# A change to a kernel

A Trainium2 kernel in raw Bass. Each change is traced through the code before it is run; then its result is given, and at the end why.

## The inputs

From the reference program:

~~~python
D_MODEL = 1024
BATCH = 1
SEQ = 256
DEPTH = 1
MEM_LEN = 256
MOBA_HEADS = 8
MOBA_HEAD_DIM = 64
MOBA_BLOCK = 256
MOBA_TOPK = 3
MOBA_Q_CHUNK = 32
RET_HEADS = 4
RET_QK_DIM = 128
RET_V_DIM = 128
RET_CHUNK = 128
ROPE_BASE = 10000.0
MEM_HEADS = 4
MEM_HEAD_DIM = 128
REL_BUCKETS = 32
REL_MAX_DIST = 2048
D_FF = 2816
CONV_WIDTH = 3
EPS = 1e-6
NEG_INF = -1e30
MOBA_W = MOBA_HEADS * MOBA_HEAD_DIM
RET_QK_W = RET_HEADS * RET_QK_DIM
RET_V_W = RET_HEADS * RET_V_DIM
MEM_W = MEM_HEADS * MEM_HEAD_DIM
IN_SIZES = (MOBA_W, MOBA_W, MOBA_W, RET_QK_W, RET_QK_W, RET_V_W, RET_V_W, MEM_W, D_MODEL, D_MODEL, D_MODEL)
IN_SPLIT_AT = tuple(int(s) for s in np.cumsum(IN_SIZES)[:-1])
D_IN = int(sum(IN_SIZES))
DEPTH_2 = 2
CHUNK = 64
RMS_EPS = 1e-6
M_HEADS = 4
M_HEAD_DIM = D_MODEL // 4
M_WIDTH = M_HEADS * M_HEAD_DIM
CONV_K = 4
P_GROUPS = 4
P_WINDOWS = (2, 4, 8, 16)
P_GROUP_DIM = D_MODEL // 4
P_WIDTH = P_GROUPS * P_GROUP_DIM
A_OUT_IN = M_WIDTH + P_WIDTH
C_HEADS = 8
def setup_inputs(seed=0):
    out = dict(first_inputs(seed))
    for name, value in second_inputs(seed + 1).items():
        if name != "x":
            out[name + "_2"] = value
    return out
def setup_inputs(seed=0):
    import zlib
    import numpy as np
    out = dict(_drawn_inputs(seed))
    spreads = {}
    factors = {'g_mix': 2.688,
     'ret_gn_gain': 5.795,
     'g_mem': 8.0,
     'g_ffn': 2.864,
     'conv_b': 2.73,
     'a_conv_b_2': 4.038,
     'a_head_norm_g_2': 7.662,
     'a_skip_2': 8.0,
     'c_norm_g_2': 8.0,
     'c_q_norm_g_2': 8.0,
     'c_kv_norm_g_2': 8.0,
     'c_qn_g_2': 8.0,
     'c_kn_g_2': 8.0}
    for name, (base, spread) in spreads.items():
        noise = np.random.default_rng([zlib.crc32(name.encode()), seed]).standard_normal(out[name].shape)
        drawn = base * np.exp(spread * noise) if base else spread * noise
        out[name] = jnp.asarray(drawn.astype(out[name].dtype))
    for name, factor in factors.items():
        out[name] = (out[name] * factor).astype(out[name].dtype)
    return out
~~~

## The kernel

This version passes the check below. Parts that the changes do not touch are left out, as marked.

~~~python
from contextlib import ExitStack
import numpy as np
import concourse.bass as bass
from concourse import mybir
F32 = mybir.dt.float32
F32R = mybir.dt.float32r
I32 = mybir.dt.int32
ALU = mybir.AluOpType
ACT = mybir.ActivationFunctionType
AX = mybir.AxisListType.X
P = 128
D = 1024
S = 256
T = S // P
KB = D // P
PIECE = 2048
RING = 3
# ... lines 18 to 36 left out
    at, first, chunks = 0, {}, []
# ... lines 38 to 77 left out
NPAR = _n
# ... lines 79 to 83 left out
HALF = {"mix": 0, "ml": 1, "mla": 2}
# ... lines 85 to 91 left out
Z0 = p0("cz")
# ... lines 93 to 107 left out
def program(nc, ins, out):
    ctx = ExitStack()
    with ctx:
        def sb(name, shape, dt=F32):
            return ctx.enter_context(nc.sbuf_tensor(name, shape, dt))
        def sem(name):
            return ctx.enter_context(nc.semaphore(name))
# ... lines 115 to 121 left out
        raw = sb("raw", [P, RING, PIECE])
        whi = sb("whi", [P, RING, PIECE], F32R)
        wlo = sb("wlo", [P, RING, PIECE], F32R)
# ... lines 125 to 169 left out
        par = sb("par", [P, NPAR])
        half = sb("half", [P, 20])
# ... lines 172 to 176 left out
        hs = sb("hs", [P, 4, T, 2])
# ... lines 178 to 187 left out
        wglo = sb("wglo", [P, KB, 8], F32R)
# ... lines 189 to 200 left out
        s_piece = [sem(f"piece_loaded{i}") for i in range(RING)]
        s_hi = sem("hi_ready")
        s_lo = sem("lo_ready")
        s_mm = sem("piece_multiplied")
        s_part = sem("chunk_in_piece_multiplied")
        s_emptied = {"act": sem("chunk_emptied_by_act"), "dve": sem("chunk_emptied_by_dve"),
                     "res": sem("residual_added")}
        s_res = s_emptied["res"]
        s_kt, s_hg, s_diag, s_rm, s_rrow, s_tap, s_tapx, s_zd = (sem(n) for n in (
            "first_tokens_multiplied", "final_gain_applied", "diagonal_ready", "row_multiplied", "row_tile_ready",
            "conv_taps_done", "xm_taps_done", "gated_by_tanh"))
        s_act = sem("act_own_order")
        s_dve = sem("dve_own_order")
        s_pool = sem("pool_own_order")
        s_x, s_par, s_mem, s_c1, s_c2, s_gfin, s_pos, s_rel = (sem(n) for n in (
            "x_loaded", "params_loaded", "mem_loaded", "consts1_loaded", "consts2_loaded",
            "gfin_loaded", "positions_loaded", "rel_loaded"))
# ... lines 218 to 223 stand in the diff
            "rel_rows", "rel_lhs", "rel_rows_copied", "bias_loaded"))
        s_rbd = [sem(f"rel_rows_stored{i}") for i in range(2)]
        s_jt, s_jte, s_js, s_jse, s_jx, s_jp, s_jpe, s_jo, s_jn = (sem(n) for n in (
            "head_turned", "head_turned_copied", "head_scored", "scores_biased", "probs_ready",
            "probs_turned", "probs_turned_copied", "head_weighed", "head_done"))
        s_rot, s_ident, s_half = sem("rotated"), sem("ident_loaded"), sem("halves_ready")
        s_tanh, s_cv, s_gelu, s_h, s_hhi, s_hlo = (sem(n) for n in (
            "tanh_ready", "conv_last_tap", "gelu_ready", "ffn_hidden", "ffn_hidden_hi", "ffn_hidden_lo"))
        s_conv, s_fhi = sem("conv_ready"), sem("form_hi_ready")
        s_gh, s_gl, s_gm, s_gg, s_gt, s_gr, s_gx, s_gct, s_gcol = (sem(n) for n in (
            "gate_weights_hi", "gate_weights_lo", "gates_multiplied", "gates_scaled", "gates_shifted",
            "gate_rows", "gate_rows_act", "gate_cols_turned", "gate_cols"))
        s_xmlo, s_silu, s_xclo, s_mixm, s_mixhi, s_mixlo, s_yb, s_ybhi, s_yblo = (sem(n) for n in (
            "xm_lo", "xc_tanh", "xc_lo", "pool_mixed", "mix_hi", "mix_lo", "yb_ready", "yb_hi", "yb_lo"))
        s_mo, s_mw, s_mx, s_mp, s_mden, s_mss, s_mn, s_mt, s_mya, s_myhi, s_mylo = (sem(n) for n in (
            "ml_scored", "ml_w", "ml_exp", "ml_probs", "ml_denominator", "ml_squares", "ml_normed", "ml_turned",
            "ya_ready", "ya_hi", "ya_lo"))
        s_sin, s_ang = sem("sines_ready"), sem("angles_ready")
        s_csq, s_csqr, s_cpe, s_crk, s_ckpe, s_ckn = (sem(n) for n in (
            "mla_squared", "mla_squares_read", "mla_pe_ready", "mla_k_rstd", "mla_k_pe_ready", "mla_k_scaled"))
        s_rs = sem("rstd_ready")
        s_ot, s_ohi, s_olo, s_cz, s_co, s_out = (sem(n) for n in (
            "mla_o_turned", "mla_o_hi", "mla_o_lo", "mla_z_multiplied", "mla_out_multiplied", "out_ready"))
        s_lpt = sem("mla_pe_turned")
        s_lt, s_ltq, s_ltp, s_ls, s_lse, s_lx, s_lp, s_lpe, s_lo_, s_ln = (sem(n) for n in (
            "mla_turned", "mla_qk_copied", "mla_pe_copied", "mla_scored", "mla_biased", "mla_probs",
            "mla_probs_turned", "mla_probs_copied", "mla_weighed", "mla_done"))
        s_gat = sem("gate_weights_loaded")
        s_rc = sem("rotary_loaded")
        s_zero = sem("zeros_ready")
        s_hm = sem("ml_h_gated")
        s_mskip = sem("ml_skip_scaled")
        s_memset = sem("memset")
        s_store = sem("out_stored")
# ... lines 258 to 262 left out
        def wait_chunk(eng, c):
            _, _, piece, part = CHUNKS[c]
            if part is None:
                eng.wait_ge(s_mm, piece + 1)
# ... lines 267 to 271 left out
        def bank(c, t=0):
            return G[2 * (c % 2) + t]
# ... lines 274 to 290 left out
        def turn_source(name, t, kb):
# ... lines 292 to 297 left out
            if name in ("ya", "yr", "ym"):
                return tok[:, {"ya": 0, "yr": 3, "ym": 7}[name], t, c]
            return tok[:, 10 + kb // 4, t, (kb % 4) * P:(kb % 4) * P + P]
# ... lines 301 to 312 left out
            if name == "zp" and n == 2:
                return (2, 3)
            return (n,) if 0 <= n < (3 if name == "zp" else count) else ()
        def rs_col(name, t):
            n = 2 * SUMS.index(name) + t
            return rstd[:, n:n + 1]
# ... lines 319 to 335 stand in the diff
                for j in range(RING):
                    sp.wait_ge(s_lo, r * RING + (j + 1 - RING))
                    sp.dma_start(raw[:, j, :], ins["weights"][bass.ds(r * RING + j, 1)]
                                 .rearrange("a p n -> p (a n)")).then_inc(s_piece[j], 16)
            for p in range(rounds * RING, NPIECES):
                sp.wait_ge(s_lo, p - RING + 1)
                sp.dma_start(raw[:, p % RING, :], ins["weights"][p]).then_inc(s_piece[p % RING], 16)
            for t in range(T):
                for h in range(2):
                    sp.wait_ge(s_out, 2 * t + h + 1)
                    sp.dma_start(out[t * P:t * P + P, h * 512:h * 512 + 512],
                                 xres[:, t, h * 512:h * 512 + 512]).then_inc(s_store, 16)
            sp.wait_ge(s_store, 64)
        @block.tensor
        def _(pe):
            mm = nc.tensor.matmul
            def passes(o, xh, xl, wh, wl, start, stop):
                mm(o, xh, wh, start=start, stop=False)
                mm(o, xh, wl, start=False, stop=False)
                return mm(o, xl, wh, start=False, stop=stop)
# ... lines 356 to 359 left out
            def piece_ready(p):
                pe.wait_ge(s_lo, p + 1)
            def tokens_piece(p, xh, xl, kbs, banks, width, first, last, mid=None):
                r = p % RING
                for t in range(T):
                    ts = slice(t * P, t * P + P)
                    for j, kb in enumerate(kbs):
                        ws = slice(j * width, (j + 1) * width)
# ... lines 368 to 373 left out
            def channels_block(r, xh, xl, kbs, off, stride, o):
                for j, kb in enumerate(kbs):
                    ws = slice(off + j * stride, off + j * stride + P)
# ... lines 377 to 379 left out
            def turn(name, which, ts=(0, 1)):
                base, n, kbs = fills(name)
                for i in which:
# ... lines 383 to 392 left out
                    if name == "ym":
                        pe.wait_ge(s_jn, job("mem", MEM_H - 1) + 1)
# ... lines 395 to 418 left out
            def crossed_piece(p, name, i_, width, mid=None):
# ... lines 420 to 423 left out
                for t in range(T):
                    ts = slice(t * P, t * P + P)
                    for j in range(4):
                        kb = 4 * (i_ // 2) + j
                        ws = slice(j * width, j * width + width)
# ... lines 429 to 435 left out
            def k_major(p, name, i_, h, t, src, first, last):
                ts = slice(t * P, t * P + P)
                for j, (xh, xl, kb) in enumerate(src):
                    ws = slice(j * D + h * 512, j * D + h * 512 + 512)
# ... lines 440 to 451 left out
            def last_two(p, name, i_):
# ... lines 453 to 461 left out
                i.then_inc(s_mm, 1)
                turn("ml" if name == "down" else "mla", (0, 1))
                for t in range(T):
                    i = k_major(p + 1, name, i_ + 1, 1, t, b, False, True)
                    i.then_inc(*((s_kt, 1) if t == 0 else (s_mm, 1)))
            def first_two_up(p):
# ... lines 468 to 480 left out
                for n in range(2):
# ... lines 482 to 485 left out
                    i.then_inc(s_mm, 1)
            def half_block(p, n, b, kb):
                r = (p + n) % RING
                ws = slice(b * P + kb * 2 * P, b * P + kb * 2 * P + P)
# ... lines 490 to 733 left out
            def z_unit(e):
# ... lines 735 to 741 left out
                ts = slice(t * P, t * P + P)
                for j in range(4):
                    kb = 4 * (i_ % 2) + j
                    ws = slice(j * 512, j * 512 + 512)
                    i = passes(bank(c, t)[:, :], x0hi[:, kb, ts], x0lo[:, kb, ts], whi[:, p % RING, ws],
                               wlo[:, p % RING, ws], kb == 0, kb == KB - 1)
                if t == 1:
                    i.then_inc(s_mm, 1)
            def out_unit(e):
# ... lines 751 to 757 left out
                ts = slice(t * P, t * P + P)
                for h in range(2):
                    for j in range(2):
                        kb = 2 * i_ + j
                        ws = slice(j * D + h * 512, j * D + h * 512 + 512)
                        i = passes(out_bank(t, h)[:, :], ohi[:, kb, ts], olo[:, kb, ts], whi[:, p % RING, ws],
                                   wlo[:, p % RING, ws], kb == 0, kb == KB - 1)
                    if i_ == 3:
                        i.then_inc(s_co, 1)
                if t == 1 and i_ < 3:
                    i.then_inc(s_mm, 1)
            def mla_tail():
                z_unit(-2)
                z_unit(-1)
                for e in range(14):
# ... lines 773 to 780 left out
                    if e < MLA_H:
                        mla_turn(e)
                    if e < 2:
                        mla_pe_turn(2 * e)
                        mla_pe_turn(2 * e + 1)
                    if e < 6:
# ... lines 787 to 805 stand in the diff
                head_prob_turn(p)
                head_score(p)
                head_turn(p)
                ml_step(p)
                for name, which in turn_steps(p):
                    turn(name, which)
# ... lines 812 to 822 left out
                    if p == p0(name) + 1:
                        turn(of, (2, 3))
                    if p == p0(name) + 2:
                        pe.wait_ge(s_tlo, fills(of)[0] + 4)
                for name, of in (("ukv", "ckv"), ("uq", "cq")):
                    if p == p0(name):
# ... lines 829 to 836 stand in the diff
                name = [n for n, *_ in PHASES if p0(n) <= p][-1]
                i_ = p - p0(name)
                r = p % RING
                if name in CROSSED:
                    mid = {p0("wout") + 3: lambda: turn("ffn", (0, 1)),
                           p0("cu") + 3: lambda: turn("ckv", (0,))}.get(p)
# ... lines 843 to 849 left out
                elif name in ("memkv", "qkv", "z", "om"):
                    xh, xl = (x1hi, x1lo) if name == "memkv" else (x0hi, x0lo)
# ... lines 852 to 854 left out
                    i = tokens_piece(p, xh, xl, range(4 * (i_ % 2), 4 * (i_ % 2) + 4),
                                     (bank(c, 0), bank(c, 1)), 512, i_ % 2 == 0, i_ % 2 == 1)
                elif name == "br":
# ... lines 858 to 861 left out
                    xh, xl = (x0hi, x0lo) if i_ >= 4 else (x1hi, x1lo)
                    kb0 = 0 if i_ // 2 == 0 else 4
                    i = tokens_piece(p, xh, xl, range(kb0, kb0 + 4), (bank(c, 0), bank(c, 1)), 512,
# ... lines 865 to 896 left out
                elif name == "wv":
                    pe.wait_ge(s_xmlo, 4)
                    for pair in range(2):
                        c = c0(name) + pair
                        chunk_free(pe, c - 2)
                        for t in range(T):
                            for h in (2 * pair, 2 * pair + 1):
                                for j in range(2):
                                    ws = slice(h * 512 + j * S, h * 512 + j * S + S)
                                    o = bank(c, t)[:, (h % 2) * S:(h % 2) * S + S]
                                    ts = slice(t * P, t * P + P)
# ... lines 908 to 911 left out
                elif name == "uq":
                    c = c0(name) + i_
                    chunk_free(pe, c - 2)
                    for t in range(T):
                        ts = slice(t * P, t * P + P)
                        for j in range(3):
                            ws = slice(j * 512, j * 512 + 512)
                            i = passes(bank(c, t)[:, :], cqhi[:, 2 + j, ts], cqlo[:, 2 + j, ts],
                                       whi[:, r, ws], wlo[:, r, ws], j == 0, j == 2)
                elif name == "ukv":
                    for n in range(2):
                        c = c0(name) + 2 * i_ + n
                        chunk_free(pe, c - 2)
                        for t in range(T):
                            ts = slice(t * P, t * P + P)
                            for j in range(2):
                                ws = slice(j * D + n * 512, j * D + n * 512 + 512)
# ... lines 929 to 932 left out
                i.then_inc(s_mm, 1)
            mla_tail()
        @block.scalar
        def _(act):
# ... lines 937 to 941 left out
            def split(p):
                if p >= NPIECES:
                    return
                act.wait_ge(s_piece[p % RING], 16 * (p // RING + 1))
                if p >= RING:
                    act.wait_ge(s_mm, p - RING + 1)
                nc.scalar.copy(whi[:, p % RING, :], raw[:, p % RING, :]).then_inc(s_hi, 1)
            def squares(name):
                n = SUMS.index(name)
                if name == "mem":
                    act.wait_ge(s_mem, 16)
# ... lines 953 to 979 left out
            def row_copy(n):
                act.wait_ge(s_rm, n)
                nc.scalar.copy(rrow[:, :], A[0][:, 0:S]).then_inc(s_rrow, 1)
            def boundary(p):
# ... lines 984 to 1010 left out
                if p == p0("xp") + 1:
                    turn_hi("ml", (2, 3))
                    split(p + 2)
# ... lines 1014 to 1018 left out
                if p == p0("cu") - 1:
                    turn_hi("mla", (0, 1))
                    split(p + 2)
                    square("mla", 1, 0)
                if p == p0("cu"):
                    square("mla", 1, 1)
                    split(p + 2)
                if p == p0("cu") + 1:
                    turn_hi("mla", (2, 3))
                    split(p + 2)
# ... lines 1029 to 1033 left out
            def input_hi(name, pairs):
                src, hi, col = (memt, x1hi, "g_mem") if name == "mem" else (xt, x0hi, "g_mix")
                for i in pairs:
                    if name == "mem":
                        act.wait_ge(s_memt[i // 2], 16)
                    else:
                        act.wait_ge(s_xt, 16)
# ... lines 1041 to 1050 stand in the diff
                act.wait_ge(s_mm, FREE[name])
                for i in which:
                    if i == 2 and name in FREE_2:
                        act.wait_ge(s_mm, FREE_2[name])
                    act.wait_ge(s_turn, base + i + 1)
                    b, m = turn_bank(name, i), min(2, kbs - 2 * i)
                    if isinstance(gain(name, 0), float):
                        last = nc.scalar.activation(
                            hi[:, d0 + 2 * i:d0 + 2 * i + 2, :].rearrange("p k s -> p (k s)"), b[:, :],
                            ACT.Copy, scale=gain(name, 0))
                    else:
                        for j in range(m):
                            last = nc.scalar.activation(hi[:, d0 + 2 * i + j, :], b[:, j * S:j * S + S],
                                                        ACT.Copy, scale=gain(name, 2 * i + j))
                    last.then_inc(s_thi, 1)
            def rel_copy(h):
# ... lines 1067 to 1069 left out
                nc.scalar.copy(brows[:, h % 2, :], A[3][:, 0:TRI]).then_inc(s_rbs, 1)
            def head_act(p):
                if head_at(p - 2) and head_at(p - 2)[0] != "ret":
                    j = job(*head_at(p - 2))
                    n = SMAX.index(j)
                    w = len((0, 1, 2, 3) if JOBS[j][0] == "mem" else (0, 1, 2)) * P
                    act.wait_ge(s_jp, n + 1)
                    nc.scalar.copy(prob_t[:, n % 2, 0:w], A[2][:, 0:w]).then_inc(s_jpe, 1)
# ... lines 1078 to 1088 left out
            def ml_act(p):
                e = p - ML0
                if 0 <= e < ML_H:
# ... lines 1092 to 1094 left out
                    nc.scalar.activation(w[:, S:TRI], w[:, S:TRI], ACT.Exp,
                                         bias=gcol[:, 0, 1, e:e + 1], scale=1.0).then_inc(s_mx, 1)
# ... lines 1097 to 1106 left out
                for h in {3: (0,), 4: (1,), 5: (2, 3)}.get(e, ()):
                    act.wait_ge(s_mya, h + 1)
                    act.wait_ge(s_mm, p0("aout"))
                    nc.scalar.activation(x1hi[:, 2 * h:2 * h + 2, :], xc[:, 2 * h:2 * h + 2, :],
                                         ACT.Copy, scale=0.5).then_inc(s_myhi, 1)
            def xc_act(p):
                i = p - p0("xm") - 2
                if 0 <= i < 4:
# ... lines 1115 to 1117 left out
                    nc.scalar.activation(prob_t[:, i % 2, :],
                                         xc[:, 2 * i:2 * i + 2, :].rearrange("p k s -> p (k s)"),
                                         ACT.Tanh, scale=0.5).then_inc(s_conv, 1)
                i = p - p0("xm") - 3
                if 0 <= i < 4:
                    act.wait_ge(s_silu, i + 1)
                    if i == 0:
                        act.wait_ge(s_mm, p0("xm"))
                    nc.scalar.activation(x1hi[:, 2 * i:2 * i + 2, :], xc[:, 2 * i:2 * i + 2, :],
                                         ACT.Copy, scale=0.5).then_inc(s_fhi, 1)
            def gates_act(p):
# ... lines 1129 to 1134 left out
                if q == 8:
                    act.wait_ge(s_gr, 2)
                    nc.scalar.activation(rows[0:4, 3, :], rows[0:4, 3, :], ACT.Exp, scale=-1.0).then_inc(s_gx, 1)
# ... lines 1138 to 1159 left out
            def k_scale(h):
# ... lines 1161 to 1163 left out
                for t in range(T):
                    i = nc.scalar.activation(kn_c[:, t, h, :], kn_c[:, t, h, :], ACT.Copy,
                                             scale=rqk[:, 1, t, h:h + 1])
                i.then_inc(s_ckn, 1)
            def z_tanh(n):
                act.wait_ge(s_csqr, 3)
                act.wait_ge(s_mm, Z0 + 2 * n + 2)
# ... lines 1171 to 1174 left out
            def mla_o_hi(h):
                act.wait_ge(s_ot, h + 1)
                if h == 0:
                    act.wait_ge(s_mm, Z0)
                nc.scalar.activation(ohi[:, h, :], A[0][:, 0:S], ACT.Copy, scale=0.5).then_inc(s_ohi, 1)
            def mla_tail():
# ... lines 1181 to 1184 left out
                for e in range(14):
# ... lines 1186 to 1189 left out
                    if 2 <= e < MLA_H + 2:
                        act.wait_ge(s_lp, e - 1)
                        nc.scalar.copy(prob_t[:, e % 2, 0:TRI], A[2][:, 0:TRI]).then_inc(s_lpe, 1)
# ... lines 1193 to 1202 left out
                    if e < 2:
                        for k in (2 * e, 2 * e + 1):
                            act.wait_ge(s_lpt, k + 1)
                            nc.scalar.copy(pe_q[:, k, :], A[3 - k % 2][:, :]).then_inc(s_ltp, 1)
                    k_scale(e + 2)
            def empty(p, late):
                for c, (owner, number, end, part) in enumerate(CHUNKS):
# ... lines 1210 to 1221 left out
                    if name in ("memkv", "qkv", "z"):
                        slot = {"memkv": (8, 9), "qkv": range(8), "z": (10, 11, 12, 13, 1, 2)}[name][n]
                        if (name, n) == ("qkv", GR):
                            for t in range(T):
                                i = nc.scalar.activation(tok[:, 11, t, :], bank(c, t)[:, :], ACT.Tanh,
                                                         scale=hrstd[:, HALF["mix"], t:t + 1])
                            i.then_inc(s_tanh, 1)
                            continue
                        if n == 0 and name != "z":
                            act.wait_ge(s_rs, RS[{"memkv": "mem", "qkv": "mix"}[name]])
# ... lines 1232 to 1237 left out
                        for t in range(T):
                            if name == "z":
                                done = nc.scalar.activation(tok[:, slot, t, :], bank(c, t)[:, :], ACT.Tanh,
                                                            scale=hrstd[:, HALF["mix"], t:t + 1])
                            else:
                                done = nc.scalar.activation(tok[:, slot, t, :], bank(c, t)[:, :], ACT.Copy,
                                                            scale=rs_col("mem" if name == "memkv" else "mix", t))
# ... lines 1245 to 1261 left out
                    elif name in ("zp", "zm"):
# ... lines 1263 to 1265 left out
                        nc.scalar.activation(dst[:, n % 2, :],
                                             z[:, 2 * n:2 * n + 2, :].rearrange("p k s -> p (k s)"),
                                             ACT.Tanh, scale=0.5).then_inc(s_tanh, 1)
# ... lines 1269 to 1274 left out
                    elif name == "om":
                        if n == 0:
                            act.wait_ge(s_yblo, 4)
                        for t in range(T):
                            done = nc.scalar.activation(om[:, t, n * 512:n * 512 + 512], bank(c, t)[:, :],
                                                        ACT.Tanh, scale=hrstd[:, HALF["ml"], t:t + 1])
                    elif name == "wv":
                        for t in range(T):
                            done = nc.scalar.copy(v_ml[:, t, n * 512:n * 512 + 512], bank(c, t)[:, :])
                    elif name in ("wq", "wk"):
                        dst = (q_ml if name == "wq" else k_ml)[:, 2 * n:2 * n + 2, :]
                        if name == "wq" and n == 0:
                            act.wait_ge(s_mm, p0("wv") + 1)
                        done = nc.scalar.activation(dst.rearrange("p k s -> p (k s)"), bank(c)[:, :],
                                                    ACT.Copy, scale=1.0 if name == "wq" else 1.0 / 16)
                    elif name == "cu":
# ... lines 1291 to 1293 left out
                        for t in range(T):
                            done = nc.scalar.activation(cu[:, t, a:a + CUW[n]], bank(c, t)[:, 0:CUW[n]],
                                                        ACT.Copy, scale=rs_col("mla", t))
                    elif name == "uq":
# ... lines 1298 to 1300 left out
                        for t in range(T):
                            done = nc.scalar.activation(dst[:, t].rearrange("p h d -> p (h d)"), bank(c, t)[:, :],
                                                        ACT.Copy, scale=rs_col("cq", t))
                    elif name == "ukv":
                        if n == 0:
                            act.wait_ge(s_rs, RS["ckv"])
                        dst = (kn_c, kn_c, v_c, v_c)[n][:, :, 4 * (n % 2):4 * (n % 2) + 4, :]
                        for t in range(T):
                            done = nc.scalar.activation(dst[:, t].rearrange("p h d -> p (h d)"), bank(c, t)[:, :],
# ... lines 1310 to 1328 stand in the diff
                empty(p - 1, True)
                for h in rel_heads(p):
                    rel_copy(h)
                head_act(p)
                ml_act(p)
                xc_act(p)
                if p == 2:
                    input_hi("mix", range(4))
                if p == 20:
                    act.wait_ge(s_gat, 16)
                    nc.scalar.copy(wghi[:, :, :], wgate[:, :, :]).then_inc(s_gh, 1)
# ... lines 1340 to 1347 left out
                if p == p0("up"):
                    act.dma_start(gfin[:, :], ins["gfin"]).then_inc(s_gfin, 16)
                    for dst, src in ((poolb[:, :, :, :].rearrange("p g t s -> p (g t s)"), "poolb"),
                                     (mtri[:, :], "mtri"), (mmla[:, :], "mmla"), (invf[:, :], "invf"),
                                     (sel[:, :, :].rearrange("p h n -> p (h n)"), "sel")):
                        act.dma_start(dst, ins[src]).then_inc(s_c2, 16)
                gates_act(p)
                i = p - p0("up")
                if 3 < i < 25 and i % 2 == 0:
                    act.wait_ge(s_h, (i - 2) // 2)
                    k = i - 4
                    nc.scalar.copy(hthi[:, k:k + 2, :], ubuf[:, (k // 2) % 2, :, :]).then_inc(s_hhi, 1)
# ... lines 1360 to 1380 left out
        def _(dve):
# ... lines 1382 to 1387 left out
            def split(p):
                if p >= NPIECES:
                    return
                dve.wait_ge(s_hi, p + 1)
                V.tensor_tensor(wlo[:, p % RING, :], raw[:, p % RING, :],
                                whi[:, p % RING, :].bitcast(F32), ALU.subtract).then_inc(s_lo, 1)
# ... lines 1394 to 1448 left out
            def residual(name, h, t):
# ... lines 1450 to 1455 left out
                V.tensor_tensor(x, bank(c, t)[:, :], x, ALU.add).then_inc(s_res, 1)
# ... lines 1457 to 1517 left out
            def tap_xm(n):
                dve.wait_ge(s_cv, 22 + n + 1)
                k = slice(2 * n, 2 * n + 2)
                V.tensor_tensor(xmlo[:, k, :].rearrange("p k s -> p (k s)"), prob[:, n % 2, :],
                                xmhi[:, k, :].rearrange("p k s -> p (k s)").bitcast(F32), ALU.subtract)\
# ... lines 1523 to 1540 left out
            def input_lo(name, pairs):
                src, hi, lo, col, n = (memt, x1hi, x1lo, "g_mem", 0) if name == "mem" else (
                    xt, x0hi, x0lo, "g_mix", 4)
                for i in pairs:
                    dve.wait_ge(s_inhi, n + i + 1)
                    for kb in (2 * i, 2 * i + 1):
# ... lines 1547 to 1559 stand in the diff
                for i in which:
                    dve.wait_ge(s_thi, base + i + 1)
                    b, m = turn_bank(name, i), min(2, kbs - 2 * i)
                    for j in range(m):
                        if isinstance(gain(name, 0), float):
                            if j:
# ... lines 1566 to 1573 left out
                        last = V.scalar_tensor_tensor(*args, ALU.mult, ALU.subtract)
# ... lines 1575 to 1703 left out
            def ya_lo(p):
                h = p - ML0 - 3
                if 0 <= h < ML_H:
                    k = slice(2 * h, 2 * h + 2)
                    dve.wait_ge(s_myhi, h + 1)
                    V.scalar_tensor_tensor(x1lo[:, k, :], xc[:, k, :], 0.5, x1hi[:, k, :].bitcast(F32),
                                           ALU.mult, ALU.subtract).then_inc(s_mylo, 1)
            def xc_dve(p):
# ... lines 1712 to 1719 left out
                if 0 <= i < 4:
                    k = slice(2 * i, 2 * i + 2)
                    dve.wait_ge(s_fhi, i + 1)
                    V.scalar_tensor_tensor(x1lo[:, k, :], xc[:, k, :], 0.5, x1hi[:, k, :].bitcast(F32),
                                           ALU.mult, ALU.subtract).then_inc(s_xclo, 1)
# ... lines 1725 to 1818 left out
            def mla_tail():
                split(Z0 + 2)
                for e in range(14):
# ... lines 1822 to 1826 left out
                    if 4 <= e < MLA_H + 4:
                        h = e - 4
                        dve.wait_ge(s_ohi, h + 1)
                        V.scalar_tensor_tensor(olo[:, h, :], A[0][:, 0:S], 0.5, ohi[:, h, :].bitcast(F32),
                                               ALU.mult, ALU.subtract).then_inc(s_olo, 1)
# ... lines 1832 to 1852 left out
            def empty(p):
                for c, (owner, number, end, part) in enumerate(CHUNKS):
# ... lines 1855 to 1859 left out
                    if name == "qkv":
                        dve.wait_ge(s_tanh, 1)
                        for t in range(T):
                            i = V.scalar_tensor_tensor(tok[:, 6, t, :], tok[:, 11, t, :], 1.0, bank(c, t)[:, :],
                                                       ALU.add, ALU.mult)
                    elif name == "br":
# ... lines 1866 to 1868 left out
                        for t in range(T):
                            i = V.scalar_tensor_tensor(tok[:, zs, t, :], tok[:, zs, t, :], 1.0, bank(c, t)[:, :],
                                                       ALU.add, ALU.mult)
                        if br >= 1:
                            order(i)
                            m = 10 + half_
                            i = V.tensor_tensor(tok[:, m, :, :], tok[:, m, :, :], tok[:, zs, :, :], ALU.add)
                    elif name in ("up", "xm", "zp", "zm"):
# ... lines 1877 to 1883 left out
                               "zm": lambda: zm[:, 2 * n:2 * n + 2, :]}[name]()
                        i = V.tensor_tensor(dst, bank(c)[:, :].rearrange("p (b s) -> p b s", b=2),
                                            rrow[:, :].unsqueeze(1).broadcast_to([P, 2, S]), ALU.mult)
                    elif name == "pool":
                        for b in range(2):
                            blk = 2 * n + b
# ... lines 1890 to 1904 stand in the diff
                late(p)
                if p == ML0 + 6:
                    ya_lo(p)
                if p not in LATE_SPLIT:
                    split(p + 2)
                head_dve(p)
# ... lines 1911 to 1915 left out
                if p == 2:
                    input_lo("mix", range(4))
                if p == 20:
                    dve.wait_ge(s_gh, 1)
                    V.tensor_tensor(wglo[:, :, :], wgate[:, :, :], wghi[:, :, :].bitcast(F32),
                                    ALU.subtract).then_inc(s_gl, 1)
# ... lines 1922 to 1929 left out
                if p0("pool") - 3 <= p <= p0("pool"):
                    b = p - (p0("pool") - 3)
                    dve.wait_ge(s_mixhi, b + 1)
                    V.tensor_tensor(x1lo[:, 2 * b:2 * b + 2, :].rearrange("p k s -> p (k s)"),
                                    A[2 + b % 2][:, :],
                                    x1hi[:, 2 * b:2 * b + 2, :].rearrange("p k s -> p (k s)").bitcast(F32),
                                    ALU.subtract).then_inc(s_mixlo, 1)
# ... lines 1937 to 1941 left out
            mla_tail()
        @block.gpsimd
        def _(pool):
            Q = nc.gpsimd
            count = [0]
            def order(i):
# ... lines 1948 to 1953 stand in the diff
            for h in range(MOBA_H):
                if h >= 2:
                    pool.wait_ge(s_rb, h - 1)
                Q.tensor_copy(relw[0:32, h % 2, :], relb[0:32, h:h + 1].broadcast_to([32, P])).then_inc(s_rbw, 1)
                if h >= 1:
# ... lines 1959 to 1962 left out
            Q.memset(ones, 1.0).then_inc(s_memset, 1)
# ... lines 1964 to 1971 left out
            for s_, c in ((3, 3), (4, 4)):
                chunk_free(pool, c0("qkv") + c)
                for t in range(T):
                    v = tok[:, s_, t, :].rearrange("p (h d) -> p h d", h=RET_H)
# ... lines 1976 to 1978 left out
                    tmp = tok[:, 12, :, :].rearrange("p t (n h d) -> p (t n) h d", n=2, h=RET_H)
                    Q.tensor_tensor(tmp[:, 0], a, cos, ALU.mult)
                    Q.tensor_tensor(tmp[:, 1], b, sin, ALU.mult)
                    Q.tensor_tensor(tmp[:, 2], a, sin, ALU.mult)
# ... lines 1983 to 1985 left out
            Q.memset(junk[:, :], 0.0).then_inc(s_rot, 1)
            for i in range(11):
# ... lines 1988 to 1990 left out
                Q.tensor_tensor(u, gbuf[:, i % 2, :, :], u, ALU.mult).then_inc(s_h, 1)
                pool.wait_ge(s_hhi, i + 1)
                Q.tensor_tensor(htlo[:, 2 * i:2 * i + 2, :], u, hthi[:, 2 * i:2 * i + 2, :].bitcast(F32),
                                ALU.subtract).then_inc(s_hlo, 1)
            Q.memset(rows[0:4, 4, :], 0.0).then_inc(s_zero, 1)
            for g in range(4):
                pool.wait_ge(s_ybhi, g + 1)
                k = slice(2 * g, 2 * g + 2)
                Q.tensor_tensor(yblo[:, k, :].rearrange("p k s -> p (k s)"), ybt[:, g, :],
                                ybhi[:, k, :].rearrange("p k s -> p (k s)").bitcast(F32),
                                ALU.subtract).then_inc(s_yblo, 1)
# ... lines 2002 to 2064 left out
def lay_out(a):
# ... lines 2066 to 2122 left out
    par = {"g_mem": cols(a["g_mem"]), "g_mix": cols(a["g_mix"]), "gn": cols(a["ret_gn_gain"]),
# ... lines 2124 to 2140 left out
def kernel(**inputs):
# ... lines 2142 to 2147 left out
    ins = {n: nc.dram_tensor(f"in_{n}", v.shape, mybir.dt.from_np(v.dtype), kind="ExternalInput").ap()
# ... lines 2149 to 2153 left out
~~~

## The check

Each version is built for the chip and then run in the instruction-level simulator with its race detector on. The run must end, and the outputs must be finite and agree with the reference within bounds. A version can fail by a data race, a semaphore race, a deadlock, NaN or inf, wrong values, a read of memory that it has not written, or a refusal by the build. The simulator fills memory that was never written with NaN and refuses most reads of bytes that still belong to an earlier tile. The race detector takes semaphore waits and drains, with what follows from them, as order. Queue order serves between TensorE's matmuls and transposes, except in the row-tile case below; on another engine it does not order a compute instruction's write after an earlier compute instruction's read, whatever the distance. It also counts as data races, when nothing orders them, two engines on one PSUM bank and 32-partition quadrant, reads included; two matmuls from different row tiles of one tiling mode into one bank and quadrant; and two Pool instructions in which different Q7 cores both read or both write the same 16 partitions, the cores being counted from each operand's start partition. A wait on an engine's compute instruction covers its earlier compute instructions. Most reads of SBUF or PSUM bytes last written under another tensor's name are refused, padding included.

## Change 1, to the kernel above

~~~diff
--- before.py
+++ after.py
@@ -218,6 +218,8 @@
         s_memt, s_xt, s_inhi, s_inlo, s_hi0, s_lo0 = (sem(n) for n in (
             "mem_columns_loaded", "x_columns_loaded", "inputs_hi", "inputs_lo", "first_half_hi", "first_half_lo"))
         s_memt = [s_memt, sem("mem_columns_loaded_2")]
+        s_half_piece = [sem(f"half_piece_loaded{i}") for i in range(2)]
+        s_warm = sem("warm_ready")
         s_ss, s_turn, s_thi, s_tlo = (sem(n) for n in (
             "squares_summed", "turned", "turned_hi", "turned_lo"))
         s_rb, s_rbw, s_rbs, s_bias = (sem(n) for n in (
@@ -319,17 +321,24 @@
         block = ctx.enter_context(nc.Block())
         @block.sync
         def _(sp):
-            sp.dma_start(par[:, :], ins["params"]).then_inc(s_par, 16)
-            for n in range(2):
+            def memory(n):
                 sp.dma_start(memt[:, 4 * n:4 * n + 4, :].rearrange("p k s -> p (k s)"),
                              ins["memt"][:, n * 4 * S:n * 4 * S + 4 * S]).then_inc(s_memt[n], 16)
-            for p in range(RING):
-                sp.dma_start(raw[:, p, :], ins["weights"][p]).then_inc(s_piece[p], 16)
-                if p == 0:
-                    sp.dma_start(tok[:, 12:14, :, :].rearrange("p a b c -> p (a b c)"), ins["mem"])\
-                        .then_inc(s_mem, 16)
-                if p == 1:
-                    sp.dma_start(xt[:, :, :].rearrange("p k s -> p (k s)"), ins["xt"]).then_inc(s_xt, 16)
+            def half_piece(p, h):
+                sp.dma_start(raw[:, p, h * D:h * D + D], ins["weights"][p][:, h * D:h * D + D])\
+                    .then_inc(s_piece[p] if h else s_half_piece[p], 16)
+            half_piece(0, 0)
+            sp.dma_start(par[:, :], ins["params"]).then_inc(s_par, 16)
+            memory(0)
+            half_piece(0, 1)
+            memory(1)
+            half_piece(1, 0)
+            half_piece(1, 1)
+            sp.wait_ge(s_memt[0], 16)
+            sp.dma_start(raw[:, 2, :], ins["weights"][2]).then_inc(s_piece[2], 16)
+            sp.wait_ge(s_piece[0], 16)
+            sp.dma_start(tok[:, 12:14, :, :].rearrange("p a b c -> p (a b c)"), ins["mem"]).then_inc(s_mem, 16)
+            sp.dma_start(xt[:, :, :].rearrange("p k s -> p (k s)"), ins["xt"]).then_inc(s_xt, 16)
             sp.dma_start(ident[:, :], ins["ident"]).then_inc(s_ident, 16)
             rounds = NPIECES // RING
             with sp.Fori(1, rounds) as r:
@@ -787,19 +796,21 @@
                         z_unit(e)
                     else:
                         out_unit(e)
-            def first_piece():
-                for half in range(2):
-                    pe.wait_ge(*((s_lo0, 1) if half == 0 else (s_lo, 1)))
-                    for t in range(T):
-                        ts = slice(t * P, t * P + P)
-                        for kb in (2 * half, 2 * half + 1):
-                            pe.wait_ge(s_inlo, kb // 2 + 1)
-                            ws = slice(kb * 512, kb * 512 + 512)
-                            i = passes(bank(0, t)[:, :], x1hi[:, kb, ts], x1lo[:, kb, ts], whi[:, 0, ws],
-                                       wlo[:, 0, ws], kb == 0, False)
-                i.then_inc(s_mm, 1)
-            first_piece()
-            for p in range(1, Z0):
+            def first_pieces():
+                for p in range(2):
+                    for half in range(2):
+                        pe.wait_ge(*((s_lo0, p + 1) if half == 0 else (s_lo, p + 1)))
+                        pe.wait_ge(s_inlo, 2 * p + half + 1)
+                        for t in range(T):
+                            ts = slice(t * P, t * P + P)
+                            for j in (2 * half, 2 * half + 1):
+                                kb = 4 * p + j
+                                ws = slice(j * 512, j * 512 + 512)
+                                i = passes(bank(0, t)[:, :], x1hi[:, kb, ts], x1lo[:, kb, ts], whi[:, p, ws],
+                                           wlo[:, p, ws], kb == 0, kb == KB - 1)
+                    i.then_inc(s_mm, 1)
+            first_pieces()
+            for p in range(2, Z0):
                 for h in rel_heads(p):
                     rel_rows(h)
                 head_weigh(p)
@@ -829,8 +840,6 @@
                         pe.wait_ge(s_tlo, sum(fills(of)[:2]))
                 if p in (p0("up") + 1, p0("down") + 10, p0("aout") + 7):
                     continue
-                if p == 1:
-                    pe.wait_ge(s_inlo, 4)
                 if p == p0("qkv"):
                     pe.wait_ge(s_inlo, 8)
                 piece_ready(p)
@@ -1041,10 +1050,10 @@
                     for kb in (2 * i, 2 * i + 1):
                         last = nc.scalar.activation(hi[:, kb, :], src[:, kb, :], ACT.Copy, scale=pcol(col, kb))
                     last.then_inc(s_inhi, 1)
-            def split_first():
-                act.wait_ge(s_piece[0], 16)
-                nc.scalar.copy(whi[:, 0, 0:D], raw[:, 0, 0:D]).then_inc(s_hi0, 1)
-                nc.scalar.copy(whi[:, 0, D:PIECE], raw[:, 0, D:PIECE]).then_inc(s_hi, 1)
+            def split_half(p, h):
+                act.wait_ge(s_piece[p] if h else s_half_piece[p], 16)
+                nc.scalar.copy(whi[:, p, h * D:h * D + D], raw[:, p, h * D:h * D + D])\
+                    .then_inc(s_hi if h else s_hi0, 1)
             def turn_hi(name, which):
                 base, _, kbs = fills(name)
                 hi, _, d0 = DEST[name]
@@ -1310,19 +1319,23 @@
                                                         ACT.Copy, scale=rs_col("ckv", t))
                     if owner == "act":
                         done.then_inc(s_emptied["act"], 1)
+            act.wait_ge(s_warm, 1)
+            nc.scalar.activation(hs[:, 0, :, 0], hs[:, 0, :, 0], ACT.Copy, scale=hs[:, 0, 0, 1:2])
+            split_half(0, 0)
             act.wait_ge(s_par, 16)
             input_hi("mem", (0, 1))
+            split_half(0, 1)
+            input_hi("mem", (2, 3))
+            split_half(1, 0)
+            split_half(1, 1)
             act.dma_start(relb[0:32, :], ins["rel_bias"]).then_inc(s_rel, 16)
             act.dma_start(onehot[:, :], ins["onehot"]).then_inc(s_c1, 16)
-            split_first()
             act.dma_start(xres[:, :, :].rearrange("p t d -> p (t d)"), ins["x"]).then_inc(s_x, 16)
             act.dma_start(decay[:, :, :].rearrange("p h n -> p (h n)"), ins["decay"]).then_inc(s_c1, 16)
             act.dma_start(rcos[:, :, :].rearrange("p t n -> p (t n)"), ins["rcos"]).then_inc(s_rc, 16)
             act.dma_start(rsin[:, :, :].rearrange("p t n -> p (t n)"), ins["rsin"]).then_inc(s_rc, 16)
             act.dma_start(wgate[:, :, :].rearrange("p k g -> p (k g)"), ins["wgate"]).then_inc(s_gat, 16)
             act.dma_start(posi[:, :], ins["positions"]).then_inc(s_pos, 16)
-            input_hi("mem", (2, 3))
-            split(1)
             for p in range(Z0):
                 if p not in LATE_SPLIT:
                     split(p + 2)
@@ -1547,13 +1560,11 @@
                         last = V.scalar_tensor_tensor(lo[:, kb, :], src[:, kb, :], pcol(col, kb),
                                                       hi[:, kb, :].bitcast(F32), ALU.mult, ALU.subtract)
                     last.then_inc(s_inlo, 1)
-            def split_first():
-                dve.wait_ge(s_hi0, 1)
-                V.tensor_tensor(wlo[:, 0, 0:D], raw[:, 0, 0:D], whi[:, 0, 0:D].bitcast(F32),
-                                ALU.subtract).then_inc(s_lo0, 1)
-                dve.wait_ge(s_hi, 1)
-                V.tensor_tensor(wlo[:, 0, D:PIECE], raw[:, 0, D:PIECE], whi[:, 0, D:PIECE].bitcast(F32),
-                                ALU.subtract).then_inc(s_lo, 1)
+            def split_half(p, h):
+                dve.wait_ge(s_hi if h else s_hi0, p + 1)
+                c = slice(h * D, h * D + D)
+                V.tensor_tensor(wlo[:, p, c], raw[:, p, c], whi[:, p, c].bitcast(F32),
+                                ALU.subtract).then_inc(s_lo if h else s_lo0, 1)
             def turn_lo(name, which):
                 base, _, kbs = fills(name)
                 hi, lo, d0 = DEST[name]
@@ -1890,15 +1901,17 @@
                             i = V.scalar_tensor_tensor(ybt[:, n, b * S:b * S + S], bank(c)[:, b * S:b * S + S],
                                                        hc(4 + blk), zp[:, blk, :], ALU.mult, ALU.mult)
                     i.then_inc(s_emptied["dve"], 1)
+            split_half(0, 0)
             dve.wait_ge(s_par, 16)
+            input_lo("mem", (0, 1))
             for o, (name, w) in ((0, ("gn", 4)), (4, ("pool_scale", 8)), (12, ("skip", 8))):
                 a = PCOL[name][0]
                 i = V.tensor_scalar(half[:, o:o + w], par[:, a:a + w], 0.5, None, ALU.mult)
             order(i)
-            input_lo("mem", (0, 1))
-            split_first()
+            split_half(0, 1)
             input_lo("mem", (2, 3))
-            split(1)
+            split_half(1, 0)
+            split_half(1, 1)
             for p in range(Z0):
                 if p == p0("uq"):
                     mla_k()
@@ -1948,6 +1961,7 @@
                 count[0] += 1
                 i.then_inc(s_pool, 1)
                 pool.wait_ge(s_pool, count[0])
+            Q.memset(hs[:, :, :, :], 0.0).then_inc(s_warm, 1)
             Q.memset(relw[32:33, :, :], 1.0).then_inc(s_memset, 1)
             pool.wait_ge(s_memset, 1)
             pool.wait_ge(s_rel, 16)
~~~

### Trace

1. The hunks in order.
- Semaphores: adds `s_half_piece[0..1]` and `s_warm`.
- Sync: pieces 0 and 1 of `raw` load in halves; h=0 goes on `s_half_piece[p]`, h=1 on `s_piece[p]`. Adds waits on `s_memt[0]` and `s_piece[0]`; moves the `mem` and `xt` loads.
- PE: `first_pieces` runs pieces 0 and 1 into `bank(0, t)`, waiting on `s_lo0`, `s_lo`, `s_inlo`; the main loop starts at p=2.
- PE: drops `pe.wait_ge(s_inlo, 4)` at p==1.
- ACT: `split_half(p, h)` replaces `split_first`; uses `whi`, `raw`, `s_hi0`, `s_hi`.
- ACT prologue: wait on `s_warm`, new activation on `hs[:, 0, :, 0]`, reordered splits, DMA issues after them.
- DVE: `split_half(p, h)` on `wlo`, `s_lo0`, `s_lo`.
- DVE prologue: reordered; `input_lo("mem", (0, 1))` now precedes the `half` writes.
- Pool: `Q.memset(hs[:, :, :, :], 0.0).then_inc(s_warm, 1)` as first instruction.

2. DMA counts. `s_piece[0]` and `s_piece[1]` each get one +16 in the prologue (h=1), `s_piece[2]` one. `split(p)` waits `16 * (p // RING + 1)`: p=2 waits 16 on slot 2, p=3 waits 32 on slot 0, p=4 waits 32 on slot 1. The counts match. Can two DMAs be in flight on one `s_piece`? Round r=1: j=0 waits `s_lo >= 1`, j=1 `s_lo >= 2`, j=2 `s_lo >= 3`. `s_lo` 1 follows `s_hi` 1, which follows `act.wait_ge(s_piece[0], 16)`. The second load starts only after the first has fully landed. Each `s_half_piece[p]` has one increment and one wait.

3. Reload of `raw` slot 0 by piece 3, bytes 0:2048 of the slot. Readers of the first half are ACT `split_half(0, 0)` and DVE `split_half(0, 0)`. `s_lo` 1 comes from DVE `split_half(0, 1)`, later on DVE than its h=0 read, and it waited `s_hi >= 1`, later on ACT than its h=0 read. A wait on a compute instruction covers that engine's earlier compute instructions, so both reads precede the reload. The first-half DMA write is ordered through `act.wait_ge(s_half_piece[0], 16)`. Slot 1 closes the same way with `s_lo >= 2`.

4. DVE reads of `raw`. `split_half(p, 0)` waits `s_hi0 >= p + 1`; ACT increments `s_hi0` at (0,0) to 1 and at (1,0) to 2, each after its half-piece wait. `split_half(p, 1)` waits `s_hi >= p + 1`; ACT gives 1 at (0,1), 2 at (1,1), 3 at `split(2)`. DVE `split(2)` waits 3 and makes `s_lo` 3. Each semaphore has one incrementing engine, so values are unambiguous.

5. PE indices. p=0, half 0: `s_lo0 >= 1`, `s_inlo >= 1`, j=0,1, kb 0,1, columns 0:1024. Half 1: `s_lo >= 1`, `s_inlo >= 2`, kb 2,3, columns 1024:2048. p=1, half 0: `s_lo0 >= 2`, `s_inlo >= 3`, kb 4,5. Half 1: `s_lo >= 2`, `s_inlo >= 4`, kb 6,7. `input_lo` pair i writes kb 2i, 2i+1 and brings `s_inlo` to i+1, so every kb is covered. `x1hi` is covered through `dve.wait_ge(s_inhi, n + i + 1)`. `start` at kb 0 and `stop` at kb 7 hold per bank; `bank(0, 0)` is `G[0]` and `bank(0, 1)` is `G[1]`. The old p=1 path used `range(4, 8)`, width 512, slot 1, last true: the same sums. `s_mm` reaches 1, then 2.

6. What p=1 of the PE loop took with it. `s_inlo >= 4` and `piece_ready(1)` reappear in step 5, so later reads of `x1hi` kb 4..7 at p=2,3 stay covered. The loop head also ran `rel_rows(h)` for `rel_heads(1)`, the head steps and `turn_steps(1)`. If `rel_heads(1)` were non-empty, ACT's `rel_copy` at p=1 would wait for ever. `rel_heads` and lines 852 to 854 are left out. The old loop began at p=1 while ACT's began at 0, which fixes only p=0 as empty.

7. Cycle search in the prologue. Pool's memset has no wait. SP issues the six loads through `half_piece(1, 1)` before its first wait; `s_memt[0]` and `s_piece[0]` belong to loads already issued. ACT waits on `s_warm`, `s_half_piece[0]`, `s_par`, `s_memt[0]`, `s_piece[0]`, `s_memt[1]`, `s_half_piece[1]`, `s_piece[1]`: all unconditional. DVE waits on those ACT steps, on `s_par` and, in `order(i)`, on its own earlier instruction. Pool's `s_rel` wait is met once ACT passes the splits, none of which needs Pool beyond the memset. No cycle forms.

8. The new activation: legality and first read. `hs` is `[P, 4, T, 2]` fp32 in SBUF. Input and output are `hs[:, 0, :, 0]`, flat elements 0 and 2 per partition. The scale is `hs[:, 0, 0, 1:2]`, element 1, a `[128, 1]` pointer. Copy with a pointer scale is the form ScalarE accepts; the Trainium skill's page "ScalarE: Activation LUTs" describes scale as an immediate or per-partition pointer. The memset writes all 16 elements under the name `hs`, and `act.wait_ge(s_warm, 1)` orders the read after it. The result is 0 times 0, finite.

9. The activation has no increment of its own. Does a later access to `hs` race with it? The next ACT instruction, `split_half(0, 0)`, increments `s_hi0`, and a wait on it covers the activation. DVE's first instruction waits `s_hi0 >= 1`, so every DVE access to `hs` follows both the activation and, through `s_warm`, the memset. PE follows via `s_lo0`. A later ACT write to `hs` would need more than queue order; ACT waits `s_mm >= 1` at `split(3)`, which follows from `s_lo0` 1 and `s_hi0` 1, hence from the activation. From there on ACT is ordered too. Pool has the order by `chunk_free(pool, c0("qkv") + c)`. The other users of `hs` are left out.

10. Pool neighbours. The new memset writes `hs` on partitions 0..127; the next writes `relw[32:33]`. Counted from operand starts, core 2 writes `hs` partitions 32..47 and core 0 writes `relw` partition 32, with no wait between them. The Trainium skill's "GPSIMD Engine Reference" warns that consecutive Pool instructions are no barrier between cores; its hazard is a read of data another core wrote. Here both only write, and to different tensors, so no byte is shared. The check's wording names partitions, not bytes: different cores both writing the same 16 partitions. Taken as worded, core 2 of the first memset and core 0 of the second both write group 32..47.

11. Is the pair ordered? The first increments `s_warm`, on which only ACT waits. Pool's first wait, `pool.wait_ge(s_memset, 1)`, comes after the second memset. Before the change the `relw[32:33]` memset was first in the printed Pool code and was followed directly by that wait, and later `relw[0:32]` copies start at partition 0. Nothing stands between the two memsets, so the condition of the check is met on every schedule.

12. Remaining moves. `input_lo("mem", (0, 1))` still follows `dve.wait_ge(s_par, 16)` and reads `pcol`, not `half`. `order(i)` still follows the `half` writes. Loads of `mem`, `xt` and `xres` keep their semaphores and waits.

13. Weighing. Counts, indices and waits of the half pieces close in steps 2 to 7. The unordered Pool pair of steps 10 and 11 occurs at the very start and on every schedule, ahead of the unseen possibility in step 6. The forecast is a data race between `Q.memset(hs...)` and `Q.memset(relw[32:33, :, :], 1.0)`.

Verdict before the run: it fails with a data race (chance of passing: 17 in 100).

### Result

The version failed with a data race.

~~~text
RaceCondition: Serialization hazard (Pool instruction with Q7 core 2 writing SBUF partitions 32-47 then Pool instruction with Q7 core 0 writing SBUF partitions 32-47): the earlier instruction is Pool instruction #5 and engine Pool is only synchronized with Pool instructions through #4 when the current instruction issues; two Q7 cores both reading, or both writing, the same 16 SBUF partitions at the same time can corrupt data and hang the Pool engine (seen on trn2 hardware). Make the Pool engine wait for the earlier instruction's completion before it issues the current one.
Earlier instruction:
I-7984 :  PL Memset out=[dt.float32@hs_set:[[16, 128], [1, 16]]] mode=Const constant=0  update:S[warm_ready]++1
Current instruction:
I-7985 :  PL Memset out=[dt.float32@relw_set+8192:[[256, 1], [1, 256]]] mode=Const constant=1065353216  update:S[memset]++1
~~~

## Trying a fix

Steps 10 and 11 found it: instruction #5, `I-7984`, is the `hs` memset, whose core 2 writes partitions 32-47; `I-7985` is the `relw[32:33]` memset, whose core 0 writes there. Pool is synchronized only through #4, so it must wait on `s_warm` between them.

~~~diff
--- before.py
+++ after.py
@@ -1963,4 +1963,5 @@
                 pool.wait_ge(s_pool, count[0])
             Q.memset(hs[:, :, :, :], 0.0).then_inc(s_warm, 1)
+            pool.wait_ge(s_warm, 1)
             Q.memset(relw[32:33, :, :], 1.0).then_inc(s_memset, 1)
             pool.wait_ge(s_memset, 1)
~~~

The added wait holds the `relw[32:33]` memset until the `hs` memset has completed, which orders the reported cores. Only that memset increments `s_warm`, once, and it waits for nothing, so no cycle forms and the wait on ACT is unaffected. No memory is added. The remaining risk is a second fault in left-out lines, such as a nonempty `rel_heads(1)` or another use of `hs`; both seem unlikely. Chance of passing: 88 in 100.

The patched version passed the check.

The run confirms the cause: with the wait on Pool the reported pair is ordered and no second fault shows, though the patched version was not run on a chip. The patch cures the fault and keeps the whole change. It gives up the overlap of the two memsets. The forecast guessed at left-out lines in calling further faults unlikely; the pass bears that out for the simulator. The try says that Pool must wait on `s_warm`, but that is not the only order that would do: the `hs` memset placed just after `pool.wait_ge(s_memset, 1)` would also be ordered with the `relw[32:33]` memset, though that version was not run.

## Why change 1 failed

The rule that decides the case is the check's: two Pool instructions that no wait or drain orders may not have different Q7 cores both read or both write the same 16 partitions, whichever tensors they touch, the cores being counted from each operand's start partition. Before the change the `relw[32:33]` memset was the first printed Pool instruction, and `pool.wait_ge(s_memset, 1)` parted it from what followed. On trn2 this hazard is real.

The trace in hindsight. Steps 10 and 11 decided it and hold. Three details are false, and none bears on the verdict: step 6 names p=2 for reads of `x1hi` kb 4..7, where the printed `range(4 * (i_ % 2), 4 * (i_ % 2) + 4)` gives kb 0..3 and only p=3 reads kb 4..7, step 7 counts six loads through `half_piece(1, 1)` where the code issues seven, and step 3 writes "bytes 0:2048" for what are 2048 fp32 elements, or 8192 bytes per partition. Steps 6 and 9 rested on left-out lines (`rel_heads`, the other users of `hs`), and step 9's Pool order via `chunk_free` was assumed from an unseen body. The patched version adds one Pool wait and passes, so for the simulator starting the PE loop at p=2 causes no deadlock, and the activation on `hs` raises no race.

To carry over. When an instruction is added to the Pool queue, compare its start partition with those of its unwaited Pool neighbours, even on different tensors. If different cores both read or both write one 16-partition group, look for a drain or a wait on Pool between them that follows the first's completion, directly or through another engine; a wait by another engine alone does not order the pair.
